# A change to a kernel

A Trainium2 kernel in raw Bass. Each change is traced through the code before it is run; then its result is given, and at the end why.

## The inputs

From the reference program:

~~~python
D_MODEL = 2048
BATCH = 1
SEQ = 256
DEPTH = 1
CHUNK = 64
LEFT_CHUNKS = 8
BAND = LEFT_CHUNKS + 1
MIX_WIDTH = D_MODEL
ATTN_WIDTH = MIX_WIDTH // 2
POOL_WIDTH = MIX_WIDTH - ATTN_WIDTH
HEAD_DIM = 128
N_HEADS = ATTN_WIDTH // HEAD_DIM
REL_CLIP = 128
POOL_WINDOWS = (2, 4, 8, 16)
N_POOL_GROUPS = len(POOL_WINDOWS)
POOL_GROUP = POOL_WIDTH // N_POOL_GROUPS
IN_WIDTH = 3 * ATTN_WIDTH + POOL_WIDTH
D_FF = 5632
CONV_WIDTH = 3
NORM_EPS = 1e-6
DEPTH_2 = 2
Q_BLOCK = 128
N_A = DEPTH_2 // 2
N_B = DEPTH_2 - N_A
RWKV_HEAD = 64
RWKV_HEADS = D_MODEL // RWKV_HEAD
DECAY_LORA = max(32, int(round(1.8 * D_MODEL ** 0.5 / 32)) * 32)
AAA_LORA = max(32, int(round(1.8 * D_MODEL ** 0.5 / 32)) * 32)
GN_EPS = 64e-5
DIFF_HEADS = D_MODEL // 256
DIFF_HEAD_DIM = D_MODEL // DIFF_HEADS // 2
SUBLN_EPS = 1e-5
DEEPNORM_ALPHA = (2.0 * DEPTH_2) ** 0.25
DEEPNORM_BETA = (8.0 * DEPTH_2) ** -0.25
LN_EPS = 1e-5
_drawn_inputs = setup_inputs
def setup_inputs(seed=0):
    out = dict(first_inputs(seed))
    for name, value in second_inputs(seed + 1).items():
        if name != "x":
            out[name + "_2"] = value
    return out
def setup_inputs(seed=0):
    import zlib
    import numpy as np
    out = dict(_drawn_inputs(seed))
    spreads = {}
    factors = {'pre_mix_g': 2.82,
     'rel_bias': 3.571,
     'pool_scale': 2.963,
     'post_mix_g': 2.988,
     'pre_ffn_g': 3.003,
     'conv_b': 5.853,
     'post_ffn_g': 4.209,
     'a_w1_2': 60.31,
     'a_w2_2': 58.872,
     'a_k_k_2': 200.0,
     'a_k_a_2': 4.022,
     'a_gn_g_2': 50.032,
     'a_gn_b_2': 200.0,
     'b_subln_g_2': 8.0,
     'ln_b_2': 3.824}
    for name, (base, spread) in spreads.items():
        noise = np.random.default_rng([zlib.crc32(name.encode()), seed]).standard_normal(out[name].shape)
        drawn = base * np.exp(spread * noise) if base else spread * noise
        out[name] = __import__('jax').numpy.asarray(drawn.astype(out[name].dtype))
    for name, factor in factors.items():
        out[name] = (out[name] * factor).astype(out[name].dtype)
    return out
~~~

## The kernel

This version passes the check below. Parts that the changes do not touch are left out, as marked.

~~~python
import math
from contextlib import ExitStack
import numpy as np
import concourse.bass as bass
from concourse import mybir
F32 = mybir.dt.float32
F32R = mybir.dt.float32r
ALU = mybir.AluOpType
ACT = mybir.ActivationFunctionType
AX = mybir.AxisListType
ds = bass.ds
P = 128
T = 256
D = 2048
KD = D // P
# ... lines 16 to 19 left out
CHUNK = 64
NCH = T // CHUNK
# ... lines 22 to 42 left out
N_PARAM = _n
# ... lines 44 to 114 left out
def program(nc, h):
# ... lines 116 to 120 left out
    def sb(scope, name, shape, dt=F32):
        return scope.enter_context(nc.sbuf_tensor(name, shape, dt))
    def dram(name, shape):
        return nc.dram_tensor(name, shape, F32, kind="Internal").ap()
    with root:
        PV = sb(root, "params", [P, N_PARAM])
# ... lines 127 to 154 left out
        with ExitStack() as s1:
# ... lines 156 to 159 left out
            ZQ, ZK, U = (Z[:, n * HT:(n + 1) * HT, :] for n in range(3))
# ... lines 161 to 165 left out
            PA = sb(s1, "pool_a", [P, HT, T])
            PB = sb(s1, "pool_b", [P, HT, T])
# ... lines 168 to 190 left out
        with ExitStack() as s1:
            K = sb(s1, "k", [P, KD, T])
            RK = sb(s1, "r_kappa", [P, 2, KD, T])
            R, KAP = RK[:, 0, :, :], RK[:, 1, :, :]
            BET = sb(s1, "beta", [P, KD, T])
            with ExitStack() as s2:
# ... lines 197 to 203 left out
                with ExitStack() as s3:
                    HTP = sb(s3, "xs_pair", [P, 2, T])
                    DEC = sb(s3, "decay", [P, 2, NCH, CHUNK + 1])
                    with ExitStack() as s4:
                        TB = sb(s4, "inverse_blocks", [P, 3, 4, CHUNK])
                        S = sb(s4, "wkv_s", [P, 4, CHUNK])
                        BONR = sb(s4, "bonus_rows", [P, T])
                        CRS = sb(s4, "cross_blocks", [P, 3, 4, CHUNK])
# ... lines 212 to 215 left out
                    XS, US = (sb(s3, n, [P, 4, CHUNK]) for n in ("wkv_x", "wkv_u"))
                    SCAN = sb(s3, "scan", [P, T])
                    GCE = sb(s3, "chunk_decay", [P, KD, NCH])
                    INVR = sb(s3, "kk_inverse_rows", [P, T])
            with ExitStack() as s2:
                G4 = sb(s2, "silu_g", [P, KD, T])
                with ExitStack() as s3:
                    LT, TT = (sb(s3, n, [P, 2, CHUNK // 2, CHUNK // 2]) for n in ("lt_blocks", "inverse"))
# ... lines 224 to 259 left out
        SIDE = root.enter_context(nc.psum_tensor("aux", [P, 4, 2 * T], F32))
        AUX = [SIDE[:, i, :] for i in range(4)]
# ... lines 262 to 301 left out
        kk_norm, kk_ready, kk_wide = sem("kk_norm"), sem("kk_ready"), sem("kk_wide")
# ... lines 303 to 311 left out
        t_loaded = [sem(f"t_loaded{m}") for m in range(3)]
# ... lines 313 to 340 left out
        H = CHUNK // 2
# ... lines 342 to 345 left out
        WOVEN = [(0, B3, R), (2, A3, V), (3, B3, G4)]
        NW = 32 * len(WOVEN)
        def slot_of(n):
            return (n if n < 8 else n + 4 if n < 16 else n + 8) % RAW
        def prep_at(f):
            return 20 + 9 * f // 4
        def pair_at(s_, p):
            return (4, 36)[s_ - 1] + 7 * p // 2
        PREP = {prep_at(f): f for f in range(KD)}
        PAIRS = {pair_at(s_, p): (s_, p) for s_ in (1, 2) for p in range(8)}
        INVERSE_FROM, INVERSE_OVER = 69, 20
        def inverse_steps(n):
            done = [min(max(0, x - INVERSE_FROM), INVERSE_OVER) * (H - 1) // INVERSE_OVER for x in (n, n + 1)]
            return range(*done)
        SCORES_AT = [12, 13, 20, 21, 28, 29, 33, 33]
        MAX_AT = [15, 16, 23, 24, 31, 32, 35, 35]
        NORM_AT = [16, 17, 24, 25, 32, 33, 36, 36]
        TURNS_AT = [16, 17, 24, 25, 32, 33, 35, 35]
        PAIR_AT = [7, 11, 15, 19, 23, 27, 31, 34]
        MIX_AT = [1, 2, 4, 5, 7, 8, 10, 11]
        DEPTH_W_O = (2, 3, 0, 1)
        def heads_at(n, table, later=0):
            return [h_ for h_, at_ in enumerate(table) if at_ + later == n]
        def diff_steps(n, first, per=4, over=8):
            return [h_ for h_ in range(over) if first + per * h_ == n]
        WIDE_AT = [38, 41, 44, 47, 55, 57, 59, 61]
        GATE_AT = [42, 46, 50, 54, 59, 61, 65, 68]
        BEFORE_Q = ALL_TILES + 2 * KD + 8
        def by_chunk(x):
            return x.rearrange("p (c t) -> p c t", c=NCH)
        lt_dram, t_dram, x_dram = dram("lt_scratch", (P, 3, H, H)), dram("t_scratch", (P, 2, H, H)), dram("x_scratch", (P, KD, T))
        g_dram, b_dram = dram("head_rstd_scratch", (3, P, T)), dram("bonus_scratch", (P, T))
        AKK, ARK, ARB = range(3)
        def small(m, n):
            return SMALL[:, m, n, :].rearrange("p (i c) -> p i c", i=4)
# ... lines 381 to 386 stand in the diff
        SPLIT_AT = [5, 9, 13, 14]
        STEPS = [(g, c) for g in range(4) for c in range(NCH)]
        def part(x, h, f, c):
            return x[64 * h:64 * h + 64, f, c * CHUNK:(c + 1) * CHUNK]
        @block.sync
        def _(sp):
            seen = Counts(sp)
            def weights(iters, at, ku=KU, kt0=0, by_depth=0, start=0):
                if by_depth:
                    for n in range(8):
                        w, col = at(0, n % 2)
                        sp.wait_ge(unit_done, seen(unit_done))
                        sp.dma_start(RAWW[:, n, :, :], w.rearrange("(k p) n -> p k n", p=P)[:, n // 2 * ku:(n // 2 + 1) * ku, ds(col, UNIT_COLS)])\
                          .then_inc(landed[n], 16)
                    iters -= 1
                if not iters:
                    return
                with seen.loop(iters, {unit_done: RAW}) as i:
                    for b in range(2):
                        w, col = at(i, b)
                        col = col + (by_depth + start)
                        wk = w.rearrange("(k p) n -> p k n", p=P)
                        for q in range(4):
                            u = 4 * b + q
                            sp.wait_ge(unit_done, seen(unit_done))
                            sp.dma_start(RAWW[:, u, 0:ku, :],
                                         wk[:, kt0 + q * ku:kt0 + (q + 1) * ku, ds(col, UNIT_COLS)])\
                              .then_inc(landed[u], 16)
            sp.dma_start(PV[:, :], h["params"]).then_inc(loaded, 16)
            for q in range(4):
                sp.dma_start(X[:, 4 * q:4 * q + 4, :], h["x_t"][4 * q * P:4 * (q + 1) * P].rearrange("(k p) t -> p k t", p=P))\
                  .then_inc(x_in[q], 16)
                for b in range(2):
                    sp.wait_ge(unit_done, seen(unit_done))
                    sp.dma_start(RAWW[:, 2 * q + b, :, :], w_in.rearrange("(k p) n -> p k n", p=P)[:, q * KU:(q + 1) * KU,
                                                                                               ds(3 * HALF + b * 256, UNIT_COLS)])\
                      .then_inc(landed[2 * q + b], 16)
            sp.dma_start(CF[:, 0:NFIX], h["consts"][:, 0:NFIX]).then_inc(const_in, 16)
            sp.dma_start(CF[:, NFIX:], h["consts"][:, CCOL["tri"]:CCOL["expand"]]).then_inc(const_in, 16)
            weights(1, lambda i, b: (w_in, 3 * HALF + b * 256), by_depth=0, start=512)
            sp.wait_ge(operand, 4)
            band0 = CCOL["band"]
            for dst, src in ((INVC[:, :, :], h["consts"][:, CCOL["invcount"]:CCOL["invcount"] + 4 * T].rearrange("p (g t) -> p g t", g=4)),
                             (TOEP[:, :, :], h["bias_rows"]),
                             (BAND[:, :, :], h["consts"][:, band0:band0 + 2 * T].rearrange("p (q t) -> p q t", q=2))):
                sp.dma_start(dst, src).then_inc(side, 16)
            for i in range(2):
                weights(1, lambda i_, b: (w_in, 2 * HALF + i * 512 + b * 256), by_depth=512)
            sp.dma_start(POOLW[:, :, :, :], h["pool_w"][0].rearrange("g (c p) d -> p g c d", p=P)).then_inc(pool_w_in, 16)
            sp.dma_start(SCAN[:, :], h["consts"][:, CCOL["scan"]:CCOL["scan"] + T]).then_inc(pool_w_in, 16)
            def unit_rows(n, w, q, col):
                sp.wait_ge(unit_done, seen(unit_done))
                sp.dma_start(RAWW[:, n % 8, :, :], w.rearrange("(k p) n -> p k n", p=P)[:, q * KU:(q + 1) * KU, col:col + UNIT_COLS])\
                  .then_inc(landed[n % 8], 16)
            for n in range(32):
                unit_rows(n, w_in, n % 4, n // 4 % 2 * HALF + n // 8 * 256)
            for n in range(8):
                unit_rows(n, h["w_o"][0], DEPTH_W_O[n // 2], n % 2 * 256)
            weights(3, lambda i, b: (h["w_o"][0], i * 512 + (512 + b * 256)))
            for t0, tiles in GROUPS:
                weights(tiles // 2, lambda i, b: (w_up, i * 256 + (t0 * P + b * FF)), by_depth=256 if t0 == 0 else 0)
                weights(4, lambda i, b: (w_down, i * 512 + b * 256), ku=tiles // 4, kt0=t0)
            weights(4, lambda i, b: (h["a_w_in_2"][0, 1], i * 512 + b * 256), by_depth=512)
            sp.wait_ge(x_ready, 16)
            sp.dma_start(x_dram, X[:, :, :]).then_inc(x_spilled, 16)
            def load_t(n):
                g, c = STEPS[n]
                m = n % 3
                src = t_dram.rearrange("(f c h) b s t -> c h b s f t", c=NCH, h=2)
# ... lines 456 to 466 stand in the diff
                for hh in range(2):
                    for b in range(2):
                        at = 64 * hh + H * b
                        sp.dma_start(dst[hh ^ f % 2, b], (XS, US)[f % 2][at:at + H, :, H * b:H * b + H]).then_inc(lt_stored[f % 2], 16)
                    sp.dma_start(dst[hh ^ f % 2, 2], (XS, US)[f % 2][64 * hh:64 * hh + H, :, H:]).then_inc(lt_stored[f % 2], 16)
            def woven_weights(n):
                s_, i, b, q = WOVEN[n // 32][0], n % 32 // 8, n // 4 % 2, n % 4
                if 12 <= n < 16:
                    sp.wait_ge(low_done, 2)
                elif 20 <= n < 24:
                    sp.wait_ge(lora_done, KD)
                else:
                    sp.wait_ge(unit_done, RAW + UNITS + (n - 4 if 8 <= n < 24 else n - 8) + 1)
                wk = h["a_w_in_2"][0, s_].rearrange("(k p) n -> p k n", p=P)
                sp.dma_start(RAWW[:, slot_of(n), :, :], wk[:, q * KU:(q + 1) * KU, i * 512 + b * 256:i * 512 + b * 256 + UNIT_COLS])\
                  .then_inc(landed[slot_of(n)], 16)
            def lora_weights_1():
                sp.wait_ge(unit_done, RAW + UNITS + 4)
                for w, n in enumerate(("a_w1_2", "a_a1_2")):
                    sp.dma_start(W1S[:, w, :, :], h[n][0].rearrange("(k p) n -> p k n", p=P)).then_inc(lora_in, 16)
            def lora_weights_2():
                sp.wait_ge(unit_done, RAW + UNITS + 12)
                for w, n in enumerate(("a_w2_2", "a_a2_2")):
                    sp.dma_start(W2S[0:LORA, w, :], h[n][0]).then_inc(lora_in, 16)
                sp.dma_start(W2S[LORA:LORA + 1, :, :], h["lora_bias"]).then_inc(lora_in, 16)
            for n in range(NW):
                if n == 8:
                    lora_weights_1()
                if n == 16:
                    lora_weights_2()
                woven_weights(n)
                if n - 17 in PREP:
                    store_lt(PREP[n - 17])
                if n == 71:
                    for even_odd in lt_stored:
# ... lines 502 to 536 left out
            for n in range(3, 4 * NCH):
# ... lines 538 to 543 left out
            sp.wait_ge(tok_done, 4 * NCH)
# ... lines 545 to 565 left out
        def _(pool):
# ... lines 567 to 576 left out
            src, dst, first = U, PA, 0
            for n, w in enumerate(POOL_WINDOWS):
                r = w // 2
                link(pool.tensor_tensor(dst[:, first:, r:], src[:, first:, r:], src[:, first:, 0:T - r], ALU.add))
                link(pool.tensor_copy(dst[:, first:, 0:r], src[:, first:, 0:r]))
                src, dst, first = dst, (PB if dst is PA else PA), first + 2
# ... lines 583 to 595 left out
            pool.memset(TT[:, :, :, :].rearrange("p b s t -> p b (s t)")[:, :, 0:H * H:H + 1], 1.0).then_inc(blanked, 1)
            pool.wait_ge(tile_done, KD)
            pool.wait_ge(bonus_sum, KD)
            link(pool.memset(CRS[:, :, :, :], 0.0))
            pool.memset(TB[:, :, :, :], 0.0).then_inc(blanked, 1)
# ... lines 601 to 604 left out
            def by_gate(p_):
                pool.wait_ge(gn_out, p_ + 1)
                y2 = BET[:, 2 * p_:2 * p_ + 2, :]
                pool.tensor_tensor(y2, y2, G4[:, 2 * p_:2 * p_ + 2, :], ALU.mult).then_inc(gn_gated, 1)
            def step(n):
# ... lines 610 to 616 left out
                y4 = BET[:, 4 * g:4 * g + 4, c * CHUNK:(c + 1) * CHUNK]
# ... lines 618 to 633 left out
        def _(pe):
# ... lines 635 to 868 left out
            def lora_first():
                pe.wait_ge(lora_in, 32)
                pe.wait_ge(xw_ready, 4)
                for w, x in enumerate((KAP, BET)):
                    for k in range(KD):
                        mm = pe.matmul(AUX[w][0:LORA, 0:T], W1S[:, w, k, :], x[:, k, :], start=(k == 0), stop=(k == KD - 1))
                    mm.then_inc(low_done, 1)
            def four_head_sums(bank, j, ready, done):
                pe.wait_ge(ready, 4 * j + 4)
                for c in range(4):
                    mm = pe.matmul(bank[32 * c:32 * c + 32, 0:T], HEADSEL[:, 30 - 2 * j:62 - 2 * j], KFR[:, (4 * j + c) % 6, :],
                                   start=(j == 0), stop=(j == 3))
                mm.then_inc(done, 4)
            def lora_second():
                pe.wait_ge(lora_in, 80)
                pe.wait_ge(low_ready, 2)
                for j in range(KD):
                    w, g = j % 2, j // 2
                    if j >= 3:
                        pe.wait_ge(sig_ready, j - 2)
                    for x in range(2):
                        f = 2 * g + x
                        mm = pe.matmul(AUX[(0, 1, 3)[j % 3]][:, x * T:(x + 1) * T], W2S[:, w, f * P:(f + 1) * P], LOW[:, w, :],
                                       start=True, stop=True)
                    mm.then_inc(lora_done, 1)
            def expand(bank, rows, f):
                for h_ in range(2):
                    mm = pe.matmul(bank[64 * h_:64 * h_ + 64, :], IDENT[0:32, 2 * f + h_:2 * f + h_ + 1].broadcast_to([32, CHUNK]), rows,
                                   start=True, stop=True)
                return mm
            def expand_of_four(bank, rows, f):
                at = 32 * (f % 4)
                for h_ in range(2):
                    r = at + 2 * (f // 4) + h_
                    mm = pe.matmul(bank[64 * h_:64 * h_ + 64, :], IDENT[at:at + 32, r:r + 1].broadcast_to([32, CHUNK]),
                                   rows[at:at + 32, :], start=True, stop=True)
                return mm
            def kk_expand(f):
# ... lines 907 to 923 stand in the diff
                if n % 32 < 4:
                    pe.wait_ge(*gates[n // 32][n % 4])
                pe.wait_ge(lo_made, seen(lo_made))
                unit(WOVEN[n // 32][1], n // 4 % 2, n % 4, slot_of(n))
                if n == 7:
                    lora_first()
                if n in (9, 11, 13, 15):
                    four_head_sums(AUX[2], (n - 9) // 2, kk_sq, kk_summed)
                if n == 15:
                    lora_second()
                if n in PREP:
                    kk_expand(PREP[n])
                if n - 7 in PREP and PREP[n - 7] % 4 == 3:
                    four_head_sums(AUX[3], PREP[n - 7] // 4, rk_ready, bonus_sum)
                if n - 8 in PREP:
                    lt_product(PREP[n - 8])
            pe.wait_ge(acc_free, seen.total(acc_free) + 4)
            pe.wait_ge(rows_out, 1)
            def quads(banks, at, n, lhs, rhs, from_tok, to_tok, start, stop):
                for j in range(2):
                    for e in range(2):
                        for h_ in ((1, 0) if e and from_tok and to_tok else (0, 1)):
                            b = h_ ^ e if to_tok else h_
                            mm = pe.matmul(banks[64 * b:64 * b + 64, e, at + j * n:at + (j + 1) * n], lhs(h_, 2 * j + e), rhs(h_, 2 * j + e),
                                           start=(start and j == 0), stop=(stop and j == 1))
                return mm
            def tok(x):
                def of(h_, i):
                    q = h_ ^ i % 2
                    return x[64 * q:64 * q + 64, i % 2 * 2 + i // 2, :]
                return of
            def tok_kind(m, kind):
                x = in_token_halves(m).rearrange("p e (k j t) -> p e k j t", k=3, j=2)
                def of(h_, i):
                    q = h_ ^ i % 2
# ... lines 959 to 966 left out
            def at(x, n):
                g, c = STEPS[n]
                return lambda h_, i: part(x, h_, 4 * g + i, c)
            def pairs(n):
# ... lines 971 to 977 left out
                quads(PAIR_BANKS, 0, P, at(K, n), rho_kappa, False, True, True, False)
                quads(PAIR_BANKS, T, CHUNK, at(BET, n), at(R, n), False, True, False, True).then_inc(prep_done, 1)
            def turns(n):
# ... lines 981 to 984 left out
                quads(TOK_BANKS, 0, CHUNK, at(V, n), centre, False, True, True, False)
                quads(TOK_BANKS, P, CHUNK, at(BET, n), one, False, True, False, False)
                quads(TOK_BANKS, T, CHUNK, at(K, n), one, False, True, False, True).then_inc(tok_done, 1)
# ... lines 988 to 1009 left out
            def x_first(n):
# ... lines 1011 to 1013 left out
                mm = quads(XU_BANKS, 0, CHUNK, tok(small(m, AKK)), tok_kind(m, V_TOK), True, True, True, n % NCH == 0)
                mm.then_inc(x_begun if n % NCH else x_done, 1)
            def x_second(n):
# ... lines 1017 to 1019 left out
                quads(XU_BANKS, 0, CHUNK, at(KAP, n), state, False, True, False, True).then_inc(x_done, 1)
            def step(n):
# ... lines 1022 to 1024 left out
                inverse, cross = block_of(TB[:, n % 3, :, :]), block_of(CRS[:, n % 3, :, :])
# ... lines 1026 to 1029 left out
                pe.wait_ge(t_loaded[n % 3], 96 * (n // 3 + 1))
                pe.wait_ge(xs_ready, n + 1)
                quads(XU_BANKS, P, CHUNK, inverse, tok(XS), True, True, True, True).then_inc(u_done, 1)
                if n:
                    pe.wait_ge(y_out, n)
                if c > 0:
                    quads(Y_BANKS, 0, CHUNK, state, at(R, n), False, False, True, False).then_inc(s_read, 1)
                pe.wait_ge(us_ready, 2 * n + 1)
                quads(XU_BANKS, T, CHUNK, cross, tok(US), True, True, True, True).then_inc(w_done, 1)
# ... lines 1039 to 1043 left out
                quads(XU_BANKS, P, CHUNK, inverse, tok(XS), True, True, True, True).then_inc(u_done, 1)
# ... lines 1045 to 1053 left out
                if c < 3:
                    quads(PAIR_BANKS, 384, CHUNK, tok_kind(m, BET_TOK), tok(US), True, False, False, True).then_inc(s_done, 1)
                if more:
                    x_first(n + 1)
                quads(Y_BANKS, 0, CHUNK, tok(US), tok(small(m, ARB)), True, False, False, True).then_inc(y_done, 1)
# ... lines 1059 to 1102 left out
            def o_widen(n):
                r, at = n // 4, 32 * (n % 4)
# ... lines 1105 to 1107 left out
                pe.matmul(AUX[1][:, T:], IDENT[at:at + 32, at:at + 1].broadcast_to([32, P]), RS5[at:at + 32, r, :], start=True, stop=True)\
# ... lines 1109 to 1132 left out
        def _(act):
# ... lines 1134 to 1137 left out
            def split_unit(u, ku=KU):
                act.wait_ge(landed[u], seen(landed[u], 16))
                act.wait_ge(unit_done, seen(unit_done))
                act.activation(WHI[:, u % 4, 0:ku, :], RAWW[:, u, 0:ku, :], ACT.Copy).then_inc(hi_made, 1)
            def split(b, ku=KU, between=None, at=3):
                for q in range(4):
                    if q == at and between is not None:
                        between()
                    split_unit(4 * b + q, ku)
            def gemm(iters, evac, pending=None, ku=KU, keep=False, ahead=False, by_depth=False, written_out=False):
# ... lines 1148 to 1155 left out
                if by_depth:
                    split(0, ku, between=lambda: out(0, 0, 7), at=2)
# ... lines 1158 to 1196 left out
            def low_out(j0, scale=1.0):
                act.activation(FOLD[:, j0:j0 + 2, :], BANKS[:, j0:j0 + 2, T:], ACT.Copy, scale=scale).then_inc(low_half, 1)
# ... lines 1199 to 1211 left out
            def operand_hi(ht, hi):
                for j in range(4):
                    act.wait_ge(normed, seen(normed))
                    act.activation(hi[:, 4 * j:4 * j + 4, :], ht[:, j % 2, :, :], ACT.Copy).then_inc(nh_made, 1)
            for j in range(4):
                act.wait_ge(normed, seen(normed))
                act.activation(A1H[:, 4 * j:4 * j + 4, :], HT1[:, j % 2, :, :], ACT.Copy).then_inc(nh_made, 1)
# ... lines 1219 to 1236 left out
            def v_out(i):
                act.wait_ge(unit_done, seen(unit_done, 8, "tile"))
                seen(acc_free, 2, "tile")
                for t_ in range(2):
                    act.activation(VTOK[:, 4 * i:4 * i + 4, t_, :], ACC[2 * (i % 2) + t_].rearrange("p (a b) -> p a b", a=4), ACT.Copy,
# ... lines 1242 to 1244 left out
            for t_ in range(2):
                act.activation(RC[:, t_:t_ + 1], AUX[1][:, t_ * P:t_ * P + 1], ACT.Copy)
                c = act.activation(RC[:, 2 + t_:3 + t_], AUX[1][:, t_ * P:t_ * P + 1], ACT.Copy, scale=HEAD_SCALE)
# ... lines 1248 to 1258 left out
            def turned_out(n):
# ... lines 1260 to 1262 left out
                act.activation(PT[:, n % 2, :], AUX[2][:, 0:384], ACT.Copy).then_inc(pt_ready, 1)
            def mix_head_hi(n):
                act.wait_ge(pv_done, n + 1)
                act.activation(B1H[:, n, :], AUX[1 if n == 7 else 3][:, 0:T], ACT.Copy).then_inc(pv_hi, 1)
            def pool_hi(n):
                ps = COL["pool_scale"] + n
                act.wait_ge(mixed, n + 1)
                act.activation(B1H[:, HT + n, :], AUX[3][:, 0:T], ACT.Copy, scale=PV[:, ps:ps + 1]).then_inc(mixed_hi, 1)
# ... lines 1271 to 1289 left out
            def by_gain(i, j0, gain):
                seen(sq_ready)
                act.wait_ge(sq_ready, seen(sq_ready, 0))
                for k in range(2):
                    kt = 4 * i + j0 + k
                    g = COL[gain] + kt
                    ins = act.activation(Y[:, kt, :], Y[:, kt, :], ACT.Copy, scale=PV[:, g:g + 1])
# ... lines 1297 to 1319 left out
            for p_ in range(8):
                act.wait_ge(x_ready, seen(x_ready))
                for k in range(2):
                    g = COL["pre_ffn_g"] + 2 * p_ + k
                    ins = act.activation(A2H[:, 2 * p_ + k, :], X[:, 2 * p_ + k, :], ACT.Copy, scale=PV[:, g:g + 1])
# ... lines 1325 to 1329 left out
            def up_evac(first):
                def split(i):
                    act.wait_ge(gated, seen(gated))
                    act.activation(B2H[:, ds(2 * i, 2), :], HG[:, :, :], ACT.Copy).then_inc(gated_hi, 1)
# ... lines 1334 to 1365 left out
            def mixed_hi_part(hi):
                def side(i, ht=HT3):
                    act.wait_ge(normed, seen(normed))
                    act.activation(hi[:, ds(4 * i, 4), :], ht[:, :, :], ACT.Copy).then_inc(nh_made, 1)
# ... lines 1370 to 1378 left out
            for p_ in range(8 + 1):
                if p_ < 8:
                    act.wait_ge(x_ready, seen(x_ready))
                    for k in range(2):
                        c = 2 * p_ + k
                        ins = act.activation(FOUR_PAIRS[p_ % 4][:, k, :], X[:, 2 * p_ + k, :], ACT.Copy, scale=OMU[:, c:c + 1])
                    ins.then_inc(x_scaled, 1)
                if p_ >= 1:
                    act.wait_ge(normed, seen(normed))
                    act.activation(A3H[:, 2 * p_ - 2:2 * p_, :], FOUR_PAIRS[(p_ - 1) % 4], ACT.Copy).then_inc(nh_made, 1)
# ... lines 1389 to 1391 left out
            def low_ready_out():
# ... lines 1393 to 1396 left out
                act.activation(LOW[0:LORA, 1, :], AUX[1][0:LORA, 0:T], ACT.Copy).then_inc(low_ready, 1)
            def kk_square(f):
                if f >= 6:
                    act.wait_ge(kk_summed, f - 5)
                if f == 0:
                    act.wait_ge(acc_free, 4 + FIRST_TILES + KD)
                c = COL["a_k_k_2"] + f
                act.activation(KFR[:, f % 6, :], K[:, f, :], ACT.Square, scale=PV[:, c:c + 1]).then_inc(kk_sq, 1)
            def sigmoids():
                for j in range(KD):
                    act.wait_ge(lora_done, j + 1)
                    act.activation((KAP, BET)[j % 2][:, j // 2 * 2:j // 2 * 2 + 2, :],
                                   AUX[(0, 1, 3)[j % 3]][:, :].rearrange("p (x t) -> p x t", x=2), ACT.Sigmoid).then_inc(sig_ready, 1)
                act.wait_ge(kk_summed, KD)
                act.activation(INVR[:, :], AUX[2][:, 0:T], ACT.Sqrt).then_inc(kk_norm, 1)
            def k_factor(f):
                c = COL["a_k_a_2"] + f
                if f == 0:
                    act.wait_ge(sig_ready, KD)
                if f >= 6:
                    act.wait_ge(bonus_sum, f - 5)
                act.activation(KFR[:, f % 6, :], BET[:, f, :], ACT.Identity, scale=PV[:, c:c + 1], bias=OKA[:, f:f + 1]).then_inc(kf_ready, 1)
            def exps(f):
                p = f % 2
                act.wait_ge(l_ready, f + 1)
                if f == 0:
                    act.wait_ge(ones_ready, 1)
                if f >= 2:
                    act.wait_ge(tile_done, f - 1)
                act.activation(DEC[:, p, :, 1:], by_chunk(LC[:, p, :]), ACT.Exp, scale=DECAY)
                act.activation(GCE[:, f, :], by_chunk(LC[:, p, :])[:, :, CHUNK - 1], ACT.Exp, scale=DECAY).then_inc(up_decays, 1)
            def inverse_exps(f):
                p = f % 2
                act.wait_ge(up_decays, f + 1)
                act.activation(LC[:, p, :], LC[:, p, :], ACT.Exp, scale=-DECAY).then_inc(decays, 1)
            def lt_out(f):
                p = f % 2
# ... lines 1434 to 1440 stand in the diff
                act.wait_ge(operand, OPERANDS + 8 * (s_ - 1) + p)
                for k in range(2):
                    c = (m - 1) * KD + 2 * p + k
                    ins = act.activation(HTP[:, k, :], X[:, 2 * p + k, :], ACT.Copy, scale=OMU[:, c:c + 1])
                ins.then_inc(x_scaled, 1)
            def pair_hi(s_, p):
                act.wait_ge(normed, seen(normed))
                act.activation((A3H, B3H)[s_ - 1][:, 2 * p:2 * p + 2, :], HTP[:, :, :], ACT.Copy).then_inc(nh_made, 1)
            def woven_out(j0):
                act.wait_ge(unit_done, seen(unit_done, 4, "tile"))
                seen(acc_free, 2, "tile")
                low_out(j0)
            def silu(k):
                act.wait_ge(acc_free, seen(acc_free, 0, "tile"))
                act.activation(G4[:, 2 * k:2 * k + 2, :], G4[:, 2 * k:2 * k + 2, :], ACT.Silu).then_inc(g_ready, 1)
            for n in range(NW):
                slot = slot_of(n)
                act.wait_ge(landed[slot], seen(landed[slot], 16))
                act.wait_ge(unit_done, seen(unit_done))
                act.activation(WHI[:, n % 4, :, :], RAWW[:, slot, :, :], ACT.Copy).then_inc(hi_made, 1)
                if n == 3:
                    pend()
                elif n % 4 == 3:
                    woven_out(n // 4 % 2 * -2 + 2)
                if n % 4 == 0 and n >= 72:
                    silu((n - 72) // 4)
                if n == 11:
                    low_ready_out()
                if 8 <= n < 16:
                    kk_square(2 * (n - 8))
                    kk_square(2 * (n - 8) + 1)
                if n == 18:
                    sigmoids()
                if n - 10 in PREP:
                    lt_out(PREP[n - 10])
# ... lines 1476 to 1485 left out
                if n == 64:
                    act.wait_ge(bonus_sum, KD)
                    act.activation(BONR[:, :], AUX[3][:, 0:T], ACT.Copy).then_inc(rows_out, 1)
# ... lines 1489 to 1491 left out
            def y_copy(n):
                g, c = STEPS[n]
                act.wait_ge(y_done, n + 1)
                y4 = BET[:, 4 * g:4 * g + 4, c * CHUNK:(c + 1) * CHUNK].rearrange("p (j e) t -> p e j t", e=2)
                act.activation(y4, by_two(Y_BANKS[:, :, 0:P]), ACT.Copy).then_inc(y_out, 1)
            def tok_copies(n):
                act.wait_ge(tok_done, n + 1)
                for a, b in ((0, P), (P, 384)):
                    act.activation(in_token_halves(n % 2)[:, :, a:b], TOK_BANKS[:, :, a:b], ACT.Copy).then_inc(tok_out, 1)
# ... lines 1501 to 1507 left out
            def operand_hi(g):
                act.wait_ge(gn_gated, 2 * g + 2)
                act.activation(C4H[:, 4 * g:4 * g + 4, :], BET[:, 4 * g:4 * g + 4, :], ACT.Copy).then_inc(gn_hi, 1)
            def step(n):
                g, c = STEPS[n]
                act.wait_ge(x_done, n + 1)
                act.activation(in_slots(XS), by_two(XU_BANKS[:, :, 0:P]), ACT.Copy).then_inc(xs_ready, 1)
# ... lines 1515 to 1517 left out
                act.activation(in_slots(US), by_two(XU_BANKS[:, :, P:T]), ACT.Copy).then_inc(us_ready, 1)
# ... lines 1519 to 1521 left out
                act.activation(in_slots(US), by_two(XU_BANKS[:, :, P:T]), ACT.Copy).then_inc(us_ready, 1)
# ... lines 1523 to 1538 left out
            for p_ in (6, 7):
                act.wait_ge(gn_gated, p_ + 1)
                act.activation(C4H[:, 2 * p_:2 * p_ + 2, :], BET[:, 2 * p_:2 * p_ + 2, :], ACT.Copy).then_inc(gn_hi, 1)
                if p_ == 6:
                    split_unit(7)
            def post_norm_gemm(which, bufs, more):
                sq, _, _, _, shift, cols = bufs
                free = LN_FREE[which]
                def square(half, a, b, src, ready):
# ... lines 1548 to 1550 left out
                    act.activation(sq[:, half, a:b, :], src, ACT.Square).then_inc(sq_ready, 1)
# ... lines 1552 to 1568 left out
                act.activation(shift[:, :], AUX[2][:, 0:T], ACT.Copy).then_inc(shift_out, 1)
            post_norm_gemm(0, L4, True)
            def gain_and_bias(which, hi=None, pairs=8):
                for p_ in range(pairs):
                    act.wait_ge(xm_ready, 8 * which + p_ + 1)
                    for k in range(2):
                        kt = 2 * p_ + k
                        g, b = COL["ln_g_2"] + which * KD + kt, COL["ln_b_2"] + which * KD + kt
                        ins = act.activation(X[:, kt, :], X[:, kt, :], ACT.Identity, scale=PV[:, g:g + 1], bias=PV[:, b:b + 1])
                    ins.then_inc(xn_ready, 1)
                    if hi is not None:
                        act.wait_ge(xn_ready, p_ + 1)
                        act.activation(hi[:, 2 * p_:2 * p_ + 2, :], X[:, 2 * p_:2 * p_ + 2, :], ACT.Copy).then_inc(nh_made, 1)
# ... lines 1582 to 1585 left out
            def v_out(i):
                act.wait_ge(unit_done, seen(unit_done, 8, "tile"))
                seen(acc_free, 2, "tile")
                for t_ in range(2):
                    act.activation(VT5[:, t_, 4 * i:4 * i + 4, :], ACC[2 * (i % 2) + t_].rearrange("p (a b) -> p a b", a=4), ACT.Copy)\
# ... lines 1591 to 1600 left out
            def diff_turned(n):
# ... lines 1602 to 1604 left out
                act.activation(PT5[:, n % 2, :], AUX[2][:, 0:384], ACT.Copy).then_inc(d_pt, 1)
            def head_out(n):
# ... lines 1607 to 1610 left out
                for d in range(2):
                    act.activation(Q5[:, 2 * n + d, :], AUX[3][:, d * T:(d + 1) * T], ACT.Copy, scale=PV[:, g + d:g + d + 1])
                act.activation(OSQ[:, n % 4, :, :], AUX[3][:, :].rearrange("p (d t) -> p d t", d=2), ACT.Square).then_inc(o_out, 1)
            def head_hi(n):
# ... lines 1615 to 1617 left out
                act.activation(C5H[:, 2 * n:2 * n + 2, :], Q5[:, 2 * n:2 * n + 2, :], ACT.Copy).then_inc(o_hi, 1)
# ... lines 1619 to 1653 left out
        def _(dve):
# ... lines 1655 to 1666 left out
            def split(b, ku=KU, between=None, at=3):
                for q in range(4):
                    if q == at and between is not None:
                        between()
                    split_unit(4 * b + q, ku)
            def gemm(iters, evac, pending=None, ku=KU, keep=False, ahead=False, by_depth=False):
# ... lines 1673 to 1680 left out
                if by_depth:
                    split(0, ku, between=lambda: out(0, 0, 7), at=2)
# ... lines 1683 to 1743 left out
            dve.tensor_scalar(OMU[:, :], PV[:, c:c + 3 * KD], -1.0, 1.0, ALU.mult, ALU.add)
            c = COL["a_k_a_2"]
            dve.tensor_scalar(OKA[:, :], PV[:, c:c + KD], -1.0, 1.0, ALU.mult, ALU.add)
            g = COL["pre_mix_g"]
            for j in range(4):
# ... lines 1749 to 1751 left out
                for k in range(4):
                    kt = 4 * j + k
                    ins = dve.tensor_scalar(HT1[:, j % 2, k, :], X[:, kt, :], PV[:, g + kt:g + kt + 1], None, ALU.mult)
# ... lines 1755 to 1812 left out
            def pool_lo(n):
                ps = COL["pool_scale"] + n
                dve.wait_ge(mixed_hi, n + 1)
                dve.scalar_tensor_tensor(B1L[:, HT + n, :], AUX[3][:, 0:T], PV[:, ps:ps + 1], B1H[:, HT + n, :].bitcast(F32),
# ... lines 1817 to 1844 left out
            def h2_low(p_):
                dve.wait_ge(nh_made, seen(nh_made))
                for k in range(2):
                    kt = 2 * p_ + k
                    g = COL["pre_ffn_g"] + kt
                    ins = dve.scalar_tensor_tensor(A2L[:, kt, :], X[:, kt, :], PV[:, g:g + 1], A2H[:, kt, :].bitcast(F32), ALU.mult, ALU.subtract)
# ... lines 1851 to 1860 left out
            def up_evac(t0):
                cw, cb = COL["conv_w"], COL["conv_b"]
                def conv(i, j0):
# ... lines 1864 to 1870 left out
                    for f in range(2):
                        ins = dve.tensor_scalar(CV[:, j0 + f, :], FOLD[:, j0 + f, :], PV[:, ds(col + (cw + 4 * KF + f), 1)],
                                                PV[:, ds(col + (cb + f), 1)], ALU.mult, ALU.add)
                    link(ins)
                    for f in range(2):
                        ins = dve.scalar_tensor_tensor(CV[:, j0 + f, 1:T], FOLD[:, j0 + f, 0:T - 1], PV[:, ds(col + (cw + 2 * KF + f), 1)],
                                                       CV[:, j0 + f, 1:T], ALU.mult, ALU.add)
                    link(ins)
                    for f in range(2):
                        ins = dve.scalar_tensor_tensor(CV[:, j0 + f, 2:T], FOLD[:, j0 + f, 0:T - 2], PV[:, ds(col + (cw + f), 1)],
# ... lines 1881 to 1919 left out
            def mix(s_, i, ht):
                g = COL["a_mu_proj_2"] + s_ * KD
                shift_diff(i)
                for k in range(4):
                    ins = dve.scalar_tensor_tensor(ht[:, k:k + 1, :], XX3[:, k:k + 1, :], PV[:, ds(4 * i + (g + k), 1)],
# ... lines 1925 to 1930 left out
            def three_mixes():
                g = COL["a_mu_lora_2"]
                def side(i):
                    mix(0, i, HT3)
                    for w, dst in enumerate((KAP, BET)):
                        for k in range(4):
                            ins = dve.scalar_tensor_tensor(dst[:, ds(4 * i + k, 1), :], XX3[:, k:k + 1, :],
                                                           PV[:, ds(4 * i + (g + w * KD + k), 1)],
# ... lines 1939 to 1952 left out
            def mix_two(p_):
# ... lines 1954 to 1956 left out
                for k in range(2):
                    ins = dve.scalar_tensor_tensor(ht[:, k, 1:], X[:, 2 * p_ + k, 0:T - 1], PV[:, c + k:c + k + 1], ht[:, k, 1:],
# ... lines 1959 to 1974 left out
                    split_unit((0, 0, 0, 3, 0, 4, 5, 0, 6, 7)[p_])
            dve.wait_ge(operand, seen.total(operand))
            pend = gemm(4, beside(K, three_mixes(), {dstep: 1, nh_made: 1, operand: 1}), keep=True, by_depth=True)
            def woven_out(n):
                s_, j = (n - 4) // 32, (n - 4) % 32 // 4
                seen(unit_done, 4, "tile")
                seen(acc_free, 2, "tile")
                if n == 39:
                    dve.wait_ge(x_spilled, 16)
                join(WOVEN[s_][2][:, 2 * j:2 * j + 2, :], n // 4 % 2 * -2 + 2)
            def mix_pair(s_, p):
                dve.wait_ge(x_scaled, 8 * s_ + p + 1)
                c = COL["a_mu_proj_2"] + WOVEN[s_][0] * KD + 2 * p
                for k in range(2):
                    ins = dve.scalar_tensor_tensor(HTP[:, k, 1:], X[:, 2 * p + k, 0:T - 1], PV[:, c + k:c + k + 1],
                                                   HTP[:, k, 1:], ALU.mult, ALU.add)
                ins.then_inc(normed, 1)
            def pair_lo(s_, p):
                dve.wait_ge(nh_made, seen(nh_made))
                hi, lo = ((A3H, A3L), (B3H, B3L))[s_ - 1]
                dve.tensor_tensor(lo[:, 2 * p:2 * p + 2, :], HTP[:, :, :], hi[:, 2 * p:2 * p + 2, :].bitcast(F32), ALU.subtract)\
                   .then_inc(operand, 1)
                seen(operand)
            def kk_rows():
                dve.wait_ge(kk_norm, 1)
                link(dve.tensor_scalar(INVR[:, :], INVR[:, :], 1e-12, None, ALU.max))
                dve.reciprocal(INVR[:, :], INVR[:, :]).then_inc(kk_inverse, 1)
            def log_decay_sum(f):
                if f == 0:
                    dve.wait_ge(sig_ready, KD)
                    dve.wait_ge(pool_w_in, 32)
                if f >= 2:
                    dve.wait_ge(tile_done, f - 1)
                dve.tensor_tensor_scan(LC[:, f % 2, :], SCAN[:, :], KAP[:, f, :], 0.0, ALU.mult, ALU.add).then_inc(l_ready, 1)
            def kk_normal(f):
# ... lines 2010 to 2016 stand in the diff
                dve.tensor_tensor(K[:, f, :], K[:, f, :], KFR[:, f % 6, :], ALU.mult).then_inc(k_scaled, 1)
            def rk_and_beta(f):
                c = COL["a_r_k_2"] + f
                dve.wait_ge(k_scaled, f + 1)
                dve.tensor_tensor(BET[:, f, :], BET[:, f, :], KAP[:, f, :], ALU.mult)
                dve.scalar_tensor_tensor(KFR[:, f % 6, :], R[:, f, :], PV[:, c:c + 1], K[:, f, :], ALU.mult, ALU.mult).then_inc(rk_ready, 1)
            def by_decays(f):
                p = f % 2
                dve.wait_ge(decays, f + 1)
                dve.wait_ge(rk_ready, f + 1)
                dve.scalar_tensor_tensor(by_chunk(KAP[:, f, :]), by_chunk(KAP[:, f, :]), -1.0, DEC[:, p, :, 0:CHUNK], ALU.mult, ALU.mult)
                dve.tensor_tensor(BET[:, f, :], BET[:, f, :], LC[:, p, :], ALU.mult)
                dve.tensor_tensor(K[:, f, :], K[:, f, :], LC[:, p, :], ALU.mult)
                dve.tensor_tensor(by_chunk(R[:, f, :]), by_chunk(R[:, f, :]), DEC[:, p, :, 1:], ALU.mult).then_inc(tile_done, 1)
            def inverse_step(s_):
                n, r = s_ + 1, H - 1 - s_
                if s_ == 0:
                    dve.wait_ge(inv_in, 16)
                    dve.wait_ge(blanked, 1)
                o = OUTER[:, 0:2 * n * r].rearrange("p (b j t) -> p b j t", b=2, j=n)
                link(dve.tensor_tensor(o, LT[:, :, s_:s_ + 1, s_ + 1:].broadcast_to([P, 2, n, r]),
                                       TT[:, :, 0:n, s_:s_ + 1].broadcast_to([P, 2, n, r]), ALU.mult))
                part = TT[:, :, 0:n, s_ + 1:H]
                ins = dve.tensor_tensor(part, part, o, ALU.add)
                if s_ < H - 2:
                    link(ins)
                else:
                    ins.then_inc(inverted, 1)
            for n in range(NW):
                dve.wait_ge(hi_made, seen(hi_made))
                dve.tensor_tensor(WLO[:, slot_of(n), :, :], RAWW[:, slot_of(n), :, :], WHI[:, n % 4, :, :].bitcast(F32), ALU.subtract)\
                   .then_inc(lo_made, 1)
                if n == 3:
                    pend()
                elif n % 4 == 3:
# ... lines 2052 to 2071 left out
            def read_pairs(n):
# ... lines 2073 to 2081 left out
                dve.tensor_tensor(slots(small(m, ARB)), by_two(PAIR_BANKS[:, :, T:384]), wide(TRI_I), ALU.mult).then_inc(rest_out, 1)
            def operand_lo(g, half=None):
                dve.wait_ge(gn_hi, g + 1 if half is None else 4 + half)
                a, b = (4 * g, 4 * g + 4) if half is None else (4 * g + 2 * half, 4 * g + 2 * half + 2)
                dve.tensor_tensor(C4L[:, a:b, :], BET[:, a:b, :], C4H[:, a:b, :].bitcast(F32), ALU.subtract).then_inc(gn_ready, b - a)
            def step(n):
# ... lines 2088 to 2095 left out
                dve.tensor_tensor(slots(XS), by_two(XU_BANKS[:, :, T:384]), slots(XS), ALU.add).then_inc(ws_ready, 1)
# ... lines 2097 to 2111 left out
                if c < 3:
                    decay = GCE[:, 4 * g:4 * g + 4, c].rearrange("p (j e) -> p e j", e=2).unsqueeze(3).broadcast_to([P, 2, 2, CHUNK])
                    dve.wait_ge(s_done, 3 * g + c + 1)
                    ps = by_two(PAIR_BANKS[:, :, 384:])
# ... lines 2116 to 2133 left out
            def head_pair(p_, rstd2):
                dve.wait_ge(bon_done, 2 * p_ + 2)
                for k in range(2):
                    f = 2 * p_ + k
                    gg = COL["a_gn_g_2"] + f
                    ins = dve.scalar_tensor_tensor(BET[:, f, :], BET[:, f, :], PV[:, gg:gg + 1], rstd2[k], ALU.mult, ALU.mult)
                link(ins)
                for k in range(2):
                    f = 2 * p_ + k
                    gb = COL["a_gn_b_2"] + f
                    ins = dve.scalar_tensor_tensor(BET[:, f, :], BET[:, f, :], PV[:, gb:gb + 1], BON[:, f, :], ALU.add, ALU.add)
# ... lines 2145 to 2222 left out
            def layer_norm(which, bufs, lo=None):
# ... lines 2224 to 2254 left out
                if lo is None:
                    for p_ in (6, 7):
                        dve.wait_ge(xm_ready, 8 + p_ + 1)
                        for kt in (2 * p_, 2 * p_ + 1):
                            g, b = COL["ln_g_2"] + which * KD + kt, COL["ln_b_2"] + which * KD + kt
                            ins = dve.tensor_scalar(X[:, kt, :], X[:, kt, :], PV[:, g:g + 1], PV[:, b:b + 1], ALU.mult, ALU.add)
# ... lines 2261 to 2266 left out
            for n in range(2):
                ins = dve.tensor_tensor(LAM[:, n:n + 1], PV[:, bl + 2 * n:bl + 2 * n + 1], PV[:, bl + 2 * n + 1:bl + 2 * n + 2], ALU.mult)
# ... lines 2269 to 2368 left out
~~~

## The check

Each version is built for the chip and then run in the instruction-level simulator with its race detector on. The run must end, and the outputs must be finite and agree with the reference within bounds. A version can fail by a data race, a semaphore race, a deadlock, NaN or inf, wrong values, a read of memory that it has not written, or a refusal by the build. The simulator fills memory that was never written with NaN and refuses most reads of bytes that still belong to an earlier tile.

## Change 1, to the kernel above

~~~diff
--- before.py
+++ after.py
@@ -381,6 +381,7 @@
         def in_token_halves(m):
             return SMALL[:, m, 4:7, :].rearrange("p a b -> p (a b)").rearrange("p (e r) -> p e r", e=2)
         PAIR_BANKS, TOK_BANKS = BANKS[:, 0:2, :], BANKS[:, 2:4, :]
+        LT_BANKS = SIDE[:, 1:3, 0:P]
         XU_BANKS, Y_BANKS = SIDE[:, 0:2, :], SIDE[:, 2:4, :]
         def by_two(x):
             return x.rearrange("p e (j t) -> p e j t", j=2)
@@ -456,11 +457,11 @@
                 for hh in range(2):
                     for b in range(2):
                         at = 64 * hh + H * b
-                        sp.dma_start(TB[at:at + H, m, :, H * b:H * b + H], src[c, hh, b, :, 4 * g:4 * g + 4, :])\
+                        sp.dma_start(TB[at:at + H, m, :, H * b:H * b + H], src[c, hh ^ c % 2, b, :, 4 * g:4 * g + 4, :])\
                           .then_inc(t_loaded[m], 16)
                 cross = lt_dram.rearrange("(f c h) b s t -> c h b s f t", c=NCH, h=2)
                 for hh in range(2):
-                    sp.dma_start(CRS[64 * hh:64 * hh + H, m, :, H:], cross[c, hh, 2, :, 4 * g:4 * g + 4, :]).then_inc(t_loaded[m], 16)
+                    sp.dma_start(CRS[64 * hh:64 * hh + H, m, :, H:], cross[c, hh ^ c % 2, 2, :, 4 * g:4 * g + 4, :]).then_inc(t_loaded[m], 16)
             def store_lt(f):
                 sp.wait_ge(lt_ready, f + 1)
                 dst = lt_dram[8 * f:8 * f + 8].rearrange("(c h) b s t -> h b s c t", h=2)
@@ -907,17 +908,18 @@
                 if f == 0:
                     pe.wait_ge(kk_inverse, 1)
                     pe.wait_ge(sig_ready, KD)
-                if f >= 2:
-                    pe.wait_ge(kk_ready, f - 1)
-                expand_of_four(AUX[f % 2 * 2][:, 0:T], INVR, f).then_inc(kk_wide, 1)
+                if f >= 1:
+                    pe.wait_ge(kk_ready, f)
+                expand_of_four(AUX[0][:, 0:T], INVR, f).then_inc(kk_wide, 1)
             def lt_product(f):
                 pe.wait_ge(tile_done, f + 1)
                 if f >= 1:
                     pe.wait_ge(lt_ready, f)
                 for c in range(NCH):
                     for h_ in range(2):
-                        mm = pe.matmul(AUX[1][64 * h_:64 * h_ + 64, c * CHUNK:(c + 1) * CHUNK], part(BET, h_, f, c), part(KAP, h_, f, c),
-                                       start=(c == 0), stop=(c == NCH - 1))
+                        b, e, j = h_ ^ c % 2, c % 2, c // 2
+                        mm = pe.matmul(LT_BANKS[64 * b:64 * b + 64, e, j * CHUNK:(j + 1) * CHUNK], part(BET, h_, f, c), part(KAP, h_, f, c),
+                                       start=(j == 0), stop=(j == 1))
                 mm.then_inc(lt_done, 1)
             gates = [quarters(operand, per) for per in (1, 2, 2)]
             for n in range(NW):
@@ -1434,7 +1436,7 @@
                 act.wait_ge(lt_done, f + 1)
                 if f >= 2:
                     act.wait_ge(lt_stored[p], 96 * (f // 2))
-                act.activation((XS, US)[p][:, :, :], by_chunk(AUX[1][:, 0:T]), ACT.Copy)\
+                act.activation((XS, US)[p][:, :, :].rearrange("p (j e) t -> p e j t", e=2), by_two(LT_BANKS), ACT.Copy)\
                    .then_inc(lt_ready, 1)
             def scaled_pair(s_, p):
                 m = WOVEN[s_][0]
@@ -2010,7 +2012,7 @@
                 c = COL["a_k_k_2"] + f
                 dve.wait_ge(l_ready, f + 1)
                 dve.wait_ge(kk_wide, f + 1)
-                dve.scalar_tensor_tensor(KAP[:, f, :], K[:, f, :], PV[:, c:c + 1], AUX[f % 2 * 2][:, 0:T], ALU.mult, ALU.mult)                   .then_inc(kk_ready, 1)
+                dve.scalar_tensor_tensor(KAP[:, f, :], K[:, f, :], PV[:, c:c + 1], AUX[0][:, 0:T], ALU.mult, ALU.mult)                   .then_inc(kk_ready, 1)
             def k_by_factor(f):
                 dve.wait_ge(kk_ready, f + 1)
                 dve.wait_ge(kf_ready, f + 1)
~~~

### Trace

1. Hunks in order.
 - `LT_BANKS = SIDE[:, 1:3, 0:P]`: a new view of AUX[1] and AUX[2], columns 0:128 of each.
 - `load_t`: TB and CRS loads index the DRAM head by `hh ^ c % 2`. The t_loaded increments keep their number.
 - `kk_expand`: always AUX[0], and waits kk_ready >= f from f = 1.
 - `lt_product`: outputs go to half b = h_ ^ c%2, bank e = c%2, columns j = c//2, with start at j == 0.
 - `lt_out`: reads both banks into XS or US through a permuted view.
 - `kk_normal`: reads AUX[0] always.

2. Shapes. LT_BANKS is [128, 2, 128]. `by_two` gives [128, 2, 2, 64]. The destination `"p (j e) t -> p e j t"` with e=2 on [128, 4, 64] gives [128, 2, 2, 64], and slot 2j+e. Block c has e = c%2, j = c//2, so it lands in slot c. c=0: bank AUX[1], columns 0:64, slot 0. c=1: AUX[2], 0:64, slot 1. c=3: AUX[2], 64:128, slot 3. The writes cover columns 0:128 on both halves of both banks, so every byte read has been written. ScalarE may read PSUM and write SBUF.

3. Does the head permutation survive the trip through DRAM? XS half b, slot c, holds head b ^ c%2. `store_lt` writes half hh to `dst[hh ^ f % 2, b]`, so the DRAM index x of (f, c) holds head x ^ f%2 ^ c%2. Loading half hh takes x = hh ^ c%2, giving head hh ^ f%2. Before the change, x held head x ^ f%2 and was loaded with x = hh, giving the same head hh ^ f%2. Concretely f=1, c=1, hh=0: US half 0 is head 1, stored at x=1; half 1 is head 0, stored at x=0. The load of half 0 reads x=1, which is head 1. `tok` wants q = h_ ^ 1, so half 0 is head 1. Equal.

4. Same for f=0, c=1: half 0 is head 1, stored at x=0; half 1 is head 0, stored at x=1. The load of half 0 reads x=1, head 0, as wanted. Last, f=15, c=3, parities 1 and 1: as in step 3. f=15 is g=3, i=3, so parity of f equals parity of i.

5. Do the three stored blocks of a head stay together? Blocks b=0, b=1 and 2 are all stored under `hh ^ f % 2`, and cross is loaded with the same `hh ^ c % 2` as TB. `inverse_step` works on every partition of LT alike, so a swap of two block rows does not alter its arithmetic. The lines moving LT and TT to and from DRAM are left out; nothing printed makes them depend on head order.

6. Accumulation flags. For each bank and half, the first matmul is j=0 with start, which clears the whole bank's bits over the two quadrants of that half; j=1 writes disjoint columns whose bits are clear and overwrites. c=0 covers AUX[1] halves 0 and 1, c=1 covers AUX[2] halves 1 and 0, c=2 and c=3 follow without start. Both halves of each bank start once.

7. Row tiles. The Trainium skill's page on PSUM says two TensorE writes from different row tiles into one bank and quadrant collide. Bank e=0, half b gets h_ = b in c=0 and c=2. Bank e=1, half b gets h_ = 1-b in c=1 and c=3. Each bank and half sees one row tile only. This is where the half swap matters, and it is consistent.

8. Who owned AUX[2] before the first `lt_product`? `four_head_sums(AUX[2], ...)` wrote it at n = 9, 11, 13, 15; ScalarE reads it for the Sqrt that raises kk_norm; DVE waits kk_norm before kk_inverse; PE waits `kk_inverse` in `kk_expand(0)` at n=20. `lt_product(0)` runs at n=28. AUX[1] held lora results; `sig_ready, KD` is awaited in the same place. Both closed.

9. Reuse between tiles. `lt_product(f)` waits lt_ready f, raised by the one activation that reads both banks. `kk_expand(f)` into AUX[0] waits kk_ready f, raised by `kk_normal(f-1)`, the sole reader. For f=1: kk_ready >= 1. For f=15: kk_ready >= 15. A single buffer needs exactly that. DVE reads AUX[0] while ScalarE reads AUX[1] and AUX[2] and the bonus sums write AUX[3]: no bank is shared.

10. After the loop. Y_BANKS includes AUX[2], now last read by `lt_out(15)`. prep_at(15) = 20 + 33 = 53, so that is ScalarE's n = 63. `rows_out` is raised at n == 64, later on ScalarE's strict FIFO, and PE waits rows_out >= 1 after the loop. Also t_loaded for step 0 follows lt_ready through the stores. For AUX[0], `kk_normal(15)` precedes tile_done 16, awaited in `lt_product(15)`. Closed.

11. Can the tighter kk_ready wait deadlock? PE at n = prep_at(f) has issued unit n and needs `kk_normal(f-1)`. prep_at is 20, 22, 24, 26, 29, ... 53, so the previous tile is two or three iterations back. WHI has four slots, so ScalarE and DVE can run up to about four units beyond PE. If `kk_normal` sits k iterations after its prep_at, DVE needs iteration m-2+k, within reach for small k. The DVE schedule lines are left out, so k is not known.

12. The other cycle: `k_factor(10)` waits bonus_sum 5, raised at n = prep_at(7)+7 = 42, which is also prep_at(10), after `kk_expand(10)`. That now needs `kk_normal(9)`, scheduled from n=40 on. ScalarE must issue that iteration's hi part before it blocks in `k_factor(10)`. With k_factor at offset k', this holds when k <= k'+2 roughly. `by_decays(f)` has to finish for PE's offset 8, so kk_normal must sit early in the chain. No printed line shows a violation.

13. `lt_out(f)` at offset 10 waits for `lt_product(f)` at offset 8, unchanged in position. ScalarE needed at m-2+k reaches lt_outs whose products are at PE iterations m-5+k or earlier, already issued for small k.

14. Weighing: the head permutation, flags, row tiles and bank ownership all close. The riskiest new access is the write of AUX[2] by `lt_product`, closed by `pe.wait_ge(kk_inverse, 1)` at the front and `pe.wait_ge(lt_ready, f)` between tiles. The remaining doubt is a deadlock through the unprinted schedule. The forecast is that the version passes.

Verdict before the run: it passes the check (chance of passing: 87 in 100).

### Result

The version passed the check. It also gave the right result on a Trainium2 chip.

## Why change 1 passed

A near version failed with a data race:

~~~text
PsumBankConflict: PSUM bank conflict (core 0): PE WRITE(aux) and the earlier DVE READ(aux) both use PSUM bank 4, partitions 0-31, and nothing orders them: the earlier instruction is DVE instruction #1160 and engine PE is only synchronized with DVE instructions through #1154.
[cut]
~~~

From that version to this one:

~~~diff
--- before.py
+++ after.py
@@ -909,7 +909,7 @@
                     pe.wait_ge(kk_inverse, 1)
                     pe.wait_ge(sig_ready, KD)
-                if f >= 2:
-                    pe.wait_ge(kk_ready, f - 1)
-                expand_of_four(AUX[0][:, f % 2 * T:f % 2 * T + T], INVR, f).then_inc(kk_wide, 1)
+                if f >= 1:
+                    pe.wait_ge(kk_ready, f)
+                expand_of_four(AUX[0][:, 0:T], INVR, f).then_inc(kk_wide, 1)
             def lt_product(f):
                 pe.wait_ge(tile_done, f + 1)
@@ -2013,5 +2013,5 @@
                 dve.wait_ge(l_ready, f + 1)
                 dve.wait_ge(kk_wide, f + 1)
-                dve.scalar_tensor_tensor(KAP[:, f, :], K[:, f, :], PV[:, c:c + 1], AUX[0][:, f % 2 * T:f % 2 * T + T], ALU.mult, ALU.mult)                   .then_inc(kk_ready, 1)
+                dve.scalar_tensor_tensor(KAP[:, f, :], K[:, f, :], PV[:, c:c + 1], AUX[0][:, 0:T], ALU.mult, ALU.mult)                   .then_inc(kk_ready, 1)
             def k_by_factor(f):
                 dve.wait_ge(kk_ready, f + 1)
~~~

The easiest break is in AUX[0]. The earlier kernel alternated `AUX[f % 2 * 2]`, so one tile of slack, `pe.wait_ge(kk_ready, f - 1)`, was enough: tile f-1 was being read from another bank. Now every tile uses `AUX[0][:, 0:T]`, and `pe.wait_ge(kk_ready, f)` keeps it right. `kk_normal(f - 1)` raises kk_ready to f only when its read is complete.

The near version also put both tiles in AUX[0], in separate halves (`f % 2 * T`), and kept the f-1 wait. That wait covers `kk_normal(f - 2)`, the last reader of the same columns, but leaves `kk_normal(f - 1)` free to read the other half while PE writes. The message reports a PE write and an earlier DVE read, both on PSUM bank 4. Bank 4 is likely AUX[0], and the pair likely `expand_of_four` for f against `kk_normal(f - 1)`; the message names neither. The message names a bank and partitions, not columns. The Trainium skill's page on PSUM states the rule: two engines are kept apart by bank and quadrant, disjoint columns included.

The matmuls moved into AUX[2] are guarded at first use by `pe.wait_ge(kk_inverse, 1)`, which follows ScalarE's Sqrt read of that bank, and between tiles by `pe.wait_ge(lt_ready, f)`.

The trace in hindsight. The forecast was right. Step 9 decided it: kk_ready >= f from `kk_normal(f-1)`, "A single buffer needs exactly that". Step 8 closed the takeover of AUX[2].

Step 7 is false in "This is where the half swap matters". With b = h_ each half of each bank would also get one row tile, h_ = b; the swap only makes bank e = 1 use h_ = 1 - b. Its conclusion, one row tile per bank and half, stands.

Steps 11 to 13 rested on left-out DVE and ScalarE schedule lines and assumed small offsets; step 5 rested partly on the left-out inverse loads. The simulator pass and the correct result on the chip settle the deadlock doubt and the head order.

To carry over. When tiles that alternated between two PSUM banks are put into one bank, check that the writer waits for the immediately preceding tile's reader on the other engine; separate columns of the bank do not replace that wait.
